# A change to a kernel

A Trainium2 kernel in raw Bass. Each change is traced through the code before it is run; then its result is given, and at the end why.

## The inputs

From the reference program:

~~~python
D_MODEL = 2048
BATCH = 1
SEQ = 512
DEPTH = 1
MIX_W = D_MODEL
ATT_W = MIX_W // 2
HEAD_DIM = 128
N_ATT_HEADS = ATT_W // HEAD_DIM
CONV_W = MIX_W // 4
CONV_TAPS = 3
POOL_W = MIX_W - ATT_W - CONV_W
POOL_WINDOWS = (2, 4, 8, 16)
POOL_GROUP = POOL_W // len(POOL_WINDOWS)
Q_BLOCK = 128
LN_EPS = 1e-5
DEEPNORM_ALPHA = (2 * DEPTH) ** 0.25
DEEPNORM_BETA = (8 * DEPTH) ** -0.25
IN_WIDTHS = (ATT_W, ATT_W, ATT_W, ATT_W, N_ATT_HEADS,
             CONV_W, CONV_W, CONV_W, CONV_W, POOL_W, POOL_W)
IN_W = sum(IN_WIDTHS)
IN_SPLITS = tuple(sum(IN_WIDTHS[:i + 1]) for i in range(len(IN_WIDTHS) - 1))
CHUNK = 64
D_MIX = D_MODEL
ATTN_WIDTH = D_MIX // 2
SSD_WIDTH = D_MIX - ATTN_WIDTH
ATTN_HEAD_DIM = 128
ATTN_Q_HEADS = ATTN_WIDTH // ATTN_HEAD_DIM
ATTN_KV_HEADS = 2
ROPE_THETA = 500000.0
ROPE_PARTIAL_DIV = 4
IDX_HEADS = 16
IDX_HEAD_DIM = 64
IDX_TOPK_MAX = 256
SSD_HEAD_DIM = 64
SSD_HEADS = SSD_WIDTH // SSD_HEAD_DIM
SSD_GROUPS = 4
SSD_STATE = 128
SSD_CONV = 4
def setup_inputs(seed=0):
    out = dict(first_inputs(seed))
    for name, value in second_inputs(seed + 1).items():
        if name != "x":
            out[name + "_2"] = value
    return out
def setup_inputs(seed=0):
    import zlib
    import numpy as np
    out = dict(_drawn_inputs(seed))
    spreads = {}
    factors = {'pool_scale': 4.027, 'conv_b_2': 8.0, 'd_skip_2': 2.692, 'ln_b_2': 5.569}
    for name, (base, spread) in spreads.items():
        noise = np.random.default_rng([zlib.crc32(name.encode()), seed]).standard_normal(out[name].shape)
        drawn = base * np.exp(spread * noise) if base else spread * noise
        out[name] = __import__('jax').numpy.asarray(drawn.astype(out[name].dtype))
    for name, factor in factors.items():
        out[name] = (out[name] * factor).astype(out[name].dtype)
    return out
~~~

## The kernel

This version passes the check below. Parts that the changes do not touch are left out, as marked.

~~~python
from contextlib import ExitStack, contextmanager
import concourse.bass as bass
from concourse import mybir
import numpy as np
P = 128
S = 512
D = 2048
QB = S // P
KT = D // P
UNIT = 1024
UK = UNIT // P
HEADS = 8
SSD_HEADS = 16
# ... lines 14 to 23 left out
T_CONV = T_HEAD1 + 4 * HEADS
T_POOL = T_CONV + 4 * 4
T_BACK1 = T_POOL + 2 * 4
T_MISC = T_BACK1 + 28
T_SSD = T_MISC + 1
T_IDX = T_SSD + 6 * GROUPS
T_KV = T_IDX + 8
T_HEAD2 = T_KV + 4
T_BACK2 = T_HEAD2 + 2 * HEADS
T_END = T_BACK2 + 16
ROUNDS = T_END // 2
HALF = D // 2
NORM_CUTS = [(0, 1024, D)] * (QB - 1) + [(0, 1024, 1536, D)]
STORED = [16 * QB, 16 * QB + 16 * (2 * QB + 1)]
# ... lines 38 to 43 stand in the diff
SPLIT = range(1, 40, 2)
STREAMED = {"A11": 0, "A12": 8, "S4": 16}
MADE_UNITS = {"A22": 0, "S2": 8, "S3": 16, "S1": 24}
MADE = 32
BLOCKS_OF = {"S3": ["C21", "C22"], "A22": ["C21"], "S2": ["C21", "C22", "C12"], "A11": ["C21", "C22", "C11", "C12"],
             "S1": ["C22", "C12"], "A12": ["C11"], "S4": ["C12"]}
FIRST_OF = {"C21": "S3", "C22": "S3", "C12": "S2", "C11": "A11"}
LAST_OF = {"C21": "A11", "C22": "S1", "C11": "A12", "C12": "S4"}
SUMMED = ["S3 0:4", "S3 4:8", "S2 0:4", "S2 4:7", "S2 7:8", "S1 0:4", "S1 4:8", "S4 0:4", "S4 4:8"]
CUT = ["S3 0:4", "S3 4:8", "S2 0:4", "S2 4:7", "S2 7:8", "S1 0:4", "S1 4:8", "S4 0:4", "S4 4:8"]
LEFT, RIGHT = slice(S // 2, S), slice(0, S // 2)
X_CUTS = [(0, 1), (1, 2)] + [(k, k + 2) for k in range(2, KT, 2)]
PC = {}
# ... lines 57 to 63 left out
        self.eng, self.sem, self.n, self.off = eng, sem, 0, 0
# ... lines 65 to 84 left out
def block_kernel(nc, x_t, x_rows, w_fg, stream, params, pool_w, ln1, ln2, rope_idx, rope_qk, out):
# ... lines 86 to 90 left out
    sums_dram = nc.dram_tensor("sums_dram", [MADE, P, UNIT], fp32, kind="Internal").ap()
    cum_dram = nc.dram_tensor("cum_dram", [HEADS, S], fp32, kind="Internal").ap()
    with ExitStack() as ctx:
        def sb(name, shape, dt=fp32):
            return ctx.enter_context(nc.sbuf_tensor(name, shape, dt))
        def sem(name):
            return ctx.enter_context(nc.semaphore(name))
# ... lines 98 to 102 left out
        raw = sb("raw", [P, 4, UNIT])
        w_hi = sb("w_hi", [P, 4, UNIT], fp32r)
        w_lo = sb("w_lo", [P, 4, UNIT], fp32r)
# ... lines 106 to 119 left out
        bias = sb("bias", [P, QB, S])
        probs = sb("probs", [P, QB, S])
        probsT_at = nc.sbuf_base
        probsT_at = nc.sbuf_base
        probsT = sb("probsT", [P, QB, S])
        wide_at = nc.sbuf_base
        wide = sb("wide", [P, D])
# ... lines 127 to 145 left out
        stats = sb("stats", [P, QB, 4, 6])
        mv = sb("mv", [P, QB, 2])
        rstd = sb("rstd", [P, QB, 2])
        top8 = sb("top8", [P, QB, 8])
        ea = sb("ea", [SSD_HEADS, 1])
        table_of = sb("table_of", [P, 1])
        late_hi = [nc.alloc_sbuf_tensor_at("late_hi0", [P, UNIT], fp32r, offset=kT_at),
                   nc.alloc_sbuf_tensor_at("late_hi1", [P, UNIT], fp32r, offset=vN_at)]
        late_lo = [nc.alloc_sbuf_tensor_at(f"late_lo{i}", [P, UNIT], fp32r, offset=raw_at + (2 + i) * 4 * UNIT) for i in range(2)]
        sum_hi = [nc.alloc_sbuf_tensor_at(f"sum_hi{i}", [P, UK, S // 2], fp32r, offset=a) for i, a in enumerate((kT_at, wide_at))]
# ... lines 156 to 166 stand in the diff
        k_hi = nc.alloc_sbuf_tensor_at("k_hi", [P, S], fp32r, offset=spare + 2 * 4 * S)
        k_lo = nc.alloc_sbuf_tensor_at("k_lo", [P, S], fp32r, offset=spare + 3 * 4 * S)
        pT_lo = nc.alloc_sbuf_tensor_at("pT_lo", [P, 3, S], fp32r, offset=spare + 4 * 4 * S)
        v_lo = nc.alloc_sbuf_tensor_at("v_lo", [P, 3, P], fp32r, offset=spare + 7 * 4 * S)
        v_hi = nc.alloc_sbuf_tensor_at("v_hi", [P, 3, P], fp32r, offset=kT_at + 4 * S)
        pT_hi = nc.alloc_sbuf_tensor_at("pT_hi", [P, 3, S], fp32r, offset=probsT_at)
        pT2_lo = [nc.alloc_sbuf_tensor_at(f"pT2_lo{j}", [P, S - P * j], fp32r, offset=wide_at + 4 * a)
                  for j, a in enumerate((0, S, 2 * S - P))]
        v2_lo = [nc.alloc_sbuf_tensor_at(f"v2_lo{g}", [P, 3, P], fp32r, offset=wide_at + 4 * (9 + 3 * g) * P) for g in range(2)]
        v2_hi = [nc.alloc_sbuf_tensor_at(f"v2_hi{g}", [P, 3, P], fp32r, offset=vN_at + 4 * S * g) for g in range(2)]
# ... lines 177 to 186 left out
        gamma = probsT[:, :, :].rearrange("p a b -> p (a b)")
        beta = wide[:, :]
        gamma1 = [kT[:, 0, :], kT[:, 1, :], rope_q[:, 0, :], rope_q[:, 1, :]]
        beta1 = [vN[:, 0, :, :].rearrange("p j n -> p (j n)"), vN[:, 1, :, :].rearrange("p j n -> p (j n)"), qT, vT]
        xdt = wide[:, 0:1024].rearrange("p (c f) -> p c f", c=QB)
        states = wide[:, 1024:2048].rearrange("p (c f) -> p c f", c=QB)
        resid = [bias, probs]
        fg_raw = vN[:, 0, 0, :].rearrange("p (k c) -> p k c", k=KT)
        def sum_src(part):
            name, k0, k1 = part[:2], int(part[3]), int(part[5])
            if name == "S1":
                return feats[:, k0:k1, RIGHT]
            if name == "S4":
# ... lines 200 to 203 left out
        def end_value(v):
            t = T_BACK2 + 14
            return 4 * (t // 2) + 2 * (t % 2) - 3 + LAST_ORDER.index(v)
        def row(r):
            return feats[:, 4 * r:4 * r + 4, :].rearrange("p a b -> p (a b)")
        def half_row(r, i):
            return row(r)[:, HALF * i:HALF * i + HALF]
        def norm_part(r, i):
            return row(r)[:, NORM_CUTS[r][i]:NORM_CUTS[r][i + 1]]
        rope_i = feats[:, 6:8, :]
        k_idx = vN[:, 1, :, :].rearrange("p j n -> p (j n)")
        blank = probs[:, 3, 0:P]
        XBC = [probs, feats]
        Z = [[probsT[:, 0, :], probsT[:, 1, :]], [feats[:, 4, :], feats[:, 5, :]]]
        LB = [rope_q[:, 0, :], rope_q[:, 1, :], vN[:, 0, :, :].rearrange("p j n -> p (j n)"), gate[:, :]]
        EB = [probsT[:, 3, :], qT[:, :], kT[:, 0, :], kT[:, 1, :]]
        SQ = [tmp[:, :], probsT[:, 2, :]]
        QI = [probs[:, 0, :], probs[:, 1, :], probs[:, 2, :], probs[:, 3, :], probsT[:, 0, :], probsT[:, 1, :],
              feats[:, 0, :], feats[:, 1, :]]
        RELU = [[vT, qT, gate], [bias[:, 0, :], vN[:, 0, :, :].rearrange("p j n -> p (j n)"), probsT[:, 3, :]]]
# ... lines 224 to 227 left out
        HALF_SETS = [B[0:2], B[2:4], [ACC[1], ACC[0]], [O, M]]
        SET_OF = [0, 1, 2, 3, 0, 1, 2, 3, 0, 1, 2, 3, 2, 3]
# ... lines 230 to 245 left out
        consts, waits_passed = sem("consts"), sem("waits_passed")
        plane_hi, planes_ready = sem("plane_hi"), sem("planes_ready")
        act_steps, dve_steps, pool_steps = sem("act_steps"), sem("dve_steps"), sem("pool_steps")
        fg_turn = sem("fg_turn")
        cum_ready, cum_turned = sem("cum_ready"), sem("cum_turned")
        cum_stored, cum_loaded = sem("cum_stored"), sem("cum_loaded")
        scores_done, logits_ready = sem("scores_done"), sem("logits_ready")
        probs_ready, probs_scaled = sem("probs_ready"), sem("probs_scaled")
        probs_turned, probsT_ready, pv_done = sem("probs_turned"), sem("probsT_ready"), sem("pv_done")
        feat_done = sem("feat_done")
# ... lines 256 to 262 stand in the diff
        resid_loaded = [sem("resid_loaded0"), sem("resid_loaded1")]
        ln_loaded, rows_taken = sem("ln_loaded"), sem("rows_taken")
        var_ready, root_ready, rstd_ready = sem("var_ready"), sem("root_ready"), sem("rstd_ready")
        rows_scaled = sem("rows_scaled")
        rest_normed, rows_summed = sem("rest_normed"), sem("rows_summed")
        rows_turned, rows_stored = sem("rows_turned"), sem("rows_stored")
        rest_scaled, act_scaled, bank_scaled = sem("rest_scaled"), sem("act_scaled"), sem("bank_scaled")
        ln1_loaded = [sem(f"ln1_loaded{db}") for db in range(4)]
        decay_kept, decay_loaded = sem("decay_kept"), [[sem(f"decay_loaded{of}{r}") for r in range(4)] for of in range(2)]
# ... lines 272 to 290 left out
        def _(sp):
            def load(m, s, made=0):
                sp.dma_start(raw[:, s, :], stream[at(4 * m + s - 2 - made), :, :].rearrange("u p n -> p (u n)"))\
                    .then_inc(raw_loaded[s], 16)
            def load_x(c):
                k0, k1 = X_CUTS[c]
                sp.dma_start(feats[:, k0:k1, :], x_t[:, k0:k1, :]).then_inc(x_loaded[c], 16)
            sp.dma_start(raw[:, 2, 0:S], stream[0:1, :, 0:S].rearrange("u p n -> p (u n)")).then_inc(half_loaded, 16)
            load_x(1)
            load_x(2)
            sp.dma_start(raw[:, 2, S:UNIT], stream[0:1, :, S:UNIT].rearrange("u p n -> p (u n)")).then_inc(raw_loaded[2], 16)
# ... lines 302 to 304 left out
            for c in range(5, len(X_CUTS)):
                load_x(c)
            load(1, 0)
            load(1, 1)
            sp.wait_ge(planes_ready, UK + 4)
            load(1, 2)
            load(1, 3)
            def load_next(m, s, made=0):
                sp.wait_ge(lo_ready, 4 * m + s - 7)
# ... lines 314 to 325 stand in the diff
                m, s = tile // 2, 2 * (tile % 2) + u
                n = 2 * (tile - T_BACK1) + u
                if n - 4 in SPLIT:
                    sp.wait_ge(split_ready, SPLIT.index(n - 4) + 1)
# ... lines 330 to 337 stand in the diff
                    k = first_pair + STREAMED[of] + 4 * pair + n % 4
                    src = stream[k:k + 1, :, :]
                else:
                    k = MADE_UNITS[of] + 4 * pair + n % 4
                    src = sums_dram[k:k + 1, :, :]
                sp.dma_start(raw[:, s, :], src.rearrange("u p n -> p (u n)")).then_inc(raw_loaded[s], 16)
            def load_decay(g, of, bufs):
                for r in range(4):
                    row = SSD_HEADS * of + 4 * g + r
                    sp.dma_start(bufs[r], decay_dram[row:row + 1, :].to_broadcast([P, S])).then_inc(decay_loaded[of][r], 16)
            m0, p0 = tile_at(T_SSD, 6)
            m_misc = tile_at(T_MISC, 0)[0]
            pair_tile = T_CONV + 7
            with sp.Fori(2, pair_tile // 2) as m:
# ... lines 352 to 360 stand in the diff
                load_next(m_misc, s, MADE)
            with sp.Fori(m_misc + 1, m0 + 2) as m:
                for s in range(4):
                    load_next(m, s, MADE)
            for g in range(GROUPS):
                for u in range(12):
                    if u == 2 * p0:
                        if g:
                            sp.wait_ge(ssd_mm, MM_STEPS * (g - 1) + 9)
                        else:
                            sp.wait_ge(decay_kept, 32)
# ... lines 372 to 375 left out
            with sp.Fori(m0 + 2 + 3 * GROUPS, ROUNDS) as m:
                for s in range(4):
                    load_next(m, s, MADE)
            sp.wait_ge(rows_stored, STORED[1])
        @block.gpsimd
        def _(pool):
# ... lines 382 to 395 left out
            def low_part(m, s, count=1):
                pool.wait_ge(hi_ready, 4 * m + s - 3)
                nc.gpsimd.tensor_sub(w_lo[:, s, :], raw[:, s, :], w_hi[:, s, :].bitcast(fp32)).then_inc(lo_ready, count)
# ... lines 399 to 419 left out
            low_parts(1, T_BACK1 // 2)
            low_part(T_BACK1 // 2, 0)
            low_part(T_BACK1 // 2, 1)
            for n in range(UNITS):
                tile = T_BACK1 + n // 2
# ... lines 425 to 437 left out
        def _(pe):
            def mm(o, a, b, start=True, stop=True, onto=False):
                return nc.tensor.matmul(o, a, b, start=start, stop=stop, skip_group_check=onto)
            def turn(o, a):
                k = a.shape[0]
                return nc.tensor.transpose(o, a, ident[0:k, 0:k])
            def project_first():
                parts = {0: 1, 4: 2, UK: 3}
                for e in range(KT):
                    u, k = divmod(e, UK)
# ... lines 448 to 455 left out
                    pe.wait_ge(planes_ready, e + 1)
# ... lines 457 to 466 left out
            def project(tile, acc_before, planes_cut=None, after={}):
# ... lines 468 to 470 left out
                for u in range(2):
                    s = 2 * p + u
                    pe.wait_ge(lo_ready, 4 * m + s - 3)
                    for k in range(UK):
                        e = u * UK + k
                        if planes_cut is not None:
                            pe.wait_ge(planes_ready, planes_cut(e))
# ... lines 478 to 485 left out
            def project_half(tile, half, acc_before=None, after_unit={}):
# ... lines 487 to 490 left out
                for u in range(2):
# ... lines 492 to 494 left out
                    for k in range(UK):
                        e = u * UK + k
                        if e % 4 == 0:
                            pe.wait_ge(planes_ready, 32 + 4 * (2 * half + 1) + e // 4 + 1)
# ... lines 499 to 506 left out
            def head_turn(a):
                for i in range(QB):
                    pe.wait_ge(probs_scaled, 4 * a + i + 1)
                    for j in range(i + 1):
                        last = turn(B[j][:, P * i:P * i + P], probs[:, i, P * j:P * j + P])
                last.then_inc(probs_turned, 1)
            def head_pv(a, g, dst=O):
# ... lines 514 to 518 left out
                mm(dst[:, S - P:S], vN[:, g, QB - 1, :], probsT[:, QB - 1, S - P:S], False, True).then_inc(pv_done, 1)
# ... lines 520 to 538 left out
            def attn_pv1(a):
                pe.wait_ge(v_ready, a + 1)
                if a:
                    pe.wait_ge(feat_done, a)
# ... lines 543 to 546 left out
                mm(O[:, S - P:S], vN[:, 0, QB - 1, :], probsT[:, QB - 1, S - P:S], False, True).then_inc(pv_done, 1)
# ... lines 548 to 573 left out
            project(tile_at(T_CONV, 0), T_CONV - 1)
            project(tile_at(T_CONV, 1), T_CONV)
            head_turn(a)
            project(tile_at(T_CONV, 2), T_CONV + 1)
            attn_pv1(a)
            project(tile_at(T_CONV, 3), T_CONV + 2)
            with pe.Fori(1, 4) as j:
                for t in range(4):
                    project(tile_at(T_CONV, t, j, 4), T_CONV + 4 * j + t - 1)
# ... lines 583 to 600 left out
            def left_side(of, e, i):
                if of[0] == "S":
                    return [sum_of(of, lo)[:, e, P * i:P * i + P] for lo in (False, True)]
                e += UK if of in ("A12", "A22") else 0
                rows = slice(P * i, P * i + P) if of == "A22" else slice(2 * P + P * i, 2 * P + P * i + P)
                return planes_hi[:, e, rows], planes_lo[:, e, rows]
            def unit_products(h, n, i):
                of, u, dst = HALVES[h][0], n % 4, HALF_SETS[SET_OF[h]][i][:, :]
                s = 2 * tile_at(T_BACK1, n // 2)[1] + n % 2
                for k in range(2):
                    hi, lo = w_hi[:, s, S * k:S * k + S], w_lo[:, s, S * k:S * k + S]
                    a_hi, a_lo = left_side(of, 2 * u + k, i)
# ... lines 613 to 616 left out
            def wait_unit(n):
                m, p = tile_at(T_BACK1, n // 2)
                if n in SPLIT:
                    pe.wait_ge(split_ready, SPLIT.index(n) + 1)
                else:
                    pe.wait_ge(lo_ready, 4 * m + 2 * p + n % 2 - 3)
            def project_sevens(after_unit):
                for h, (of, pair) in enumerate(HALVES):
                    if h == 2:
                        pe.wait_ge(acc_taken, T_BACK1)
                    if h == 3:
                        pe.wait_ge(feat_done, 16)
                    if h >= 4:
                        before = max(g for g in range(h) if SET_OF[g] == SET_OF[h])
                        pe.wait_ge(parts_taken, before + 1)
                    if h == len(HALVES) - 1:
                        break
                    for u in range(4):
                        n = 4 * h + u
                        wait_unit(n)
                        if of[0] == "S":
                            part = [c for c in CUT if c[:2] == of and int(c[3]) < 2 * u + 2][-1]
                            pe.wait_ge(sums_ready, CUT.index(part) + 1)
                        if of in ("A11", "A22"):
                            pe.wait_ge(planes_ready, 16 + (UK if of == "A22" else 0) + 2 * u + 2)
# ... lines 642 to 656 left out
            def project_back(blk, first, after_unit, after_row_block):
                for db in range(4):
                    if db >= 2:
                        pe.wait_ge(rows_taken, 4 * (db - 1))
                    for q in range(4 if db < 3 else 1):
                        m, p = tile_at(first, 4 * db + q)
                        for u in range(2):
                            s = 2 * p + u
                            pe.wait_ge(lo_ready, 4 * m + s - 3)
                            for k in range(2):
                                n = 4 * q + 2 * u + k
                                if db == 0:
                                    pe.wait_ge(planes_ready, 48 + n + 1)
# ... lines 670 to 688 left out
            def turn_rows(r, blocks=range(4)):
                pe.wait_ge(rows_scaled, r + 1)
                pe.wait_ge(rest_scaled, r + 1)
                for b in blocks:
                    if r == 0:
                        pe.wait_ge(parts_taken, 10)
                    elif r < 3 or b >= 2:
                        pe.wait_ge(planes_ready, 32 + 4 * (r - 1) + (b if r < 3 else b - 2) + 1)
# ... lines 697 to 709 left out
            def prepare():
                pe.wait_ge(prep_turn, 5)
                srcs = [cumT[:, :]] + [bias[0:SSD_HEADS, k, :] for k in range(4)]
# ... lines 713 to 842 left out
            pe.wait_ge(feat_done, a + 16)
            project_back(1, T_BACK2, {1: lambda: head_turn(a), 3: lambda: head_pv(a, 1, B[0])}, {})
        @block.scalar
        def _(act):
# ... lines 847 to 871 left out
            def take(tile, dst, count, func=ACT.Copy):
                m, p = tile
                act.wait_ge(unit_used, 4 * m + 2 * p + 2)
                signal(nc.scalar.activation(dst, ACC[p][:, :], func), acc_taken, count)
            def take_gate(tile, count):
                take(tile, gate[:, :], count, ACT.Silu)
            def load_table(func):
                step(nc.scalar.activation(table_of[:, :], ones[:, 0:1], func))
            def head_exps(a):
                for i in range(QB):
                    n = P * (i + 1)
                    act.wait_ge(logits_ready, 4 * a + i + 1)
                    signal(nc.scalar.activation(probs[:, i, 0:n], probs[:, i, 0:n], ACT.Exp, bias=nmax[:, i:i + 1],
# ... lines 885 to 890 left out
            def cut_early(blk, first, after_four=None):
                act.wait_ge(unit_used, 2 * first - 1)
                act.wait_ge(feat_done, 24 * blk + EARLY[blk])
# ... lines 894 to 916 left out
            for c, (k0, k1) in enumerate(X_CUTS):
# ... lines 918 to 920 left out
                if c == 2:
                    round_first(0, slice(S, UNIT), raw_loaded[2], 2)
                if c == 4:
                    round_first(1, slice(0, UNIT), raw_loaded[3], 3)
# ... lines 925 to 929 left out
            signal(nc.scalar.activation(xs, M[0:HEADS, :], ACT.Identity,
                                        bias=par[0:HEADS, PC["b_f"]:PC["b_f"] + 1]), acc_taken, 1)
# ... lines 932 to 937 left out
            signal(nc.scalar.activation(ls, ls, ACT.Ln, bias=1.0), fg_turn, 2)
# ... lines 939 to 956 left out
            for h in range(1, HEADS):
# ... lines 958 to 970 left out
                act.wait_ge(feat_done, h)
# ... lines 972 to 975 left out
            def conv_tiles(j):
                for k, dst in enumerate((qT[:, :], kT[:, 0, :], vT[:, :], gate[:, :])):
                    t = tile_at(T_CONV, k, j, 4)
                    turn_round(t)
                    if k == 0:
                        act.wait_ge(feat_done, HEADS + j)
                    take(t, dst, T_CONV + 4 * j + k + 1, ACT.Silu if k == 3 else ACT.Copy)
            for k, dst in enumerate((qT[:, :], kT[:, 0, :], vT[:, :], gate[:, :])):
                t = tile_at(T_CONV, k)
                turn_round(t)
                if k == 3:
                    act.wait_ge(feat_done, HEADS)
                take(t, dst, T_CONV + k + 1, ACT.Silu if k == 3 else ACT.Copy)
                if k == 1:
                    round_probs(HEADS - 1)
            act.wait_ge(feat_done, HEADS)
# ... lines 992 to 994 left out
            def cut_sum(part):
                name, k = part[:2], slice(int(part[3]), int(part[5]))
                if name == "S3":
                    act.wait_ge(pool_in, 3)
                if name == "S1":
                    act.wait_ge(unit_used, 2 * T_BACK1)
                if name == "S4":
                    act.wait_ge(unit_used, 2 * T_BACK1 + 8)
                act.wait_ge(planes_summed, SUMMED.index(part) + 1)
                signal(nc.scalar.activation(sum_of(name)[:, k, :], sum_src(part), ACT.Copy), sum_cut, CUT.index(part) + 1)
            def load_resid(rows_in, db):
                act.dma_start(resid[db % 2][:, :, :],
                              rows_in[:, S * db:S * db + S].rearrange("(m p) d -> p m d", p=P))\
                    .then_inc(resid_loaded[db % 2], 16)
            for n in range(4):
                t = tile_at(T_POOL, 2 * n)
                turn_round(t)
                act.wait_ge(feat_done, HEADS + 4 + n)
# ... lines 1013 to 1019 left out
                else:
                    cut_early(0, T_BACK1, lambda: round_unit(t[0] + 1, 2 * t[1]))
                take(t, padded[:, 16:16 + S], T_POOL + 2 * n + 2)
            def back_and_norm(blk, first, rows_in, after_cut):
# ... lines 1024 to 1026 left out
                def load_rows(r0, dst):
                    for r in (r0, r0 + 1):
                        act.dma_start(dst[r - r0], rows_in[P * r:P * r + P, :]).then_inc(resid_loaded[r0 // 2], 16)
                act.wait_ge(unit_used, 2 * first)
                if blk == 0:
                    round_back(3)
                    act.wait_ge(feat_done, 15)
                    for n in range(UK, 12):
                        cut_hi(n, 16 + n + 1)
                    round_back(4)
                    for n in range(12, 15):
                        cut_hi(n, 16 + n + 1)
                    round_back(5)
                    act.wait_ge(sums_stored, 64 * 8)
                    load_rows(0, [t[:, :, :].rearrange("p a b -> p (a b)") for t in resid])
                    round_back(6)
                    round_back(7)
                    round_back(8)
                    act.wait_ge(feat_done, 16)
                    cut_hi(KT - 1, 16 + KT)
                    for n in range(9, 44):
# ... lines 1048 to 1061 stand in the diff
                        if n == KT - 1:
                            turn_round(tile_at(first, 0))
                            turn_round(tile_at(first, 1))
                            act.wait_ge(feat_done, 16 * (blk + 1))
                        cut_hi(BACK_ORDER[blk][n], 16 + 32 * blk + n + 1)
                        if n in after_cut:
                            after_cut[n]()
                    act.wait_ge(rows_stored, STORED[0])
                    load_resid(rows_in, 0)
                    load_resid(rows_in, 1)
# ... lines 1072 to 1088 left out
                def root(r):
                    n = 4 * blk + r + 1
                    act.wait_ge(var_ready, n)
                    signal(nc.scalar.activation(rstd[:, r, 0:1], mv[:, r, 1:2], ACT.Sqrt, bias=EPS), root_ready, n)
                def scale_rows(r, part):
                    n = 4 * blk + r + 1
                    act.wait_ge(rstd_ready, n)
                    signal(nc.scalar.activation(part, part, ACT.Identity, bias=rstd[:, r, 1:2], scale=rstd[:, r, 0:1]),
# ... lines 1097 to 1102 left out
                def cut_turned(r, blocks=range(4)):
                    for b in blocks:
                        n, bank = 4 * r + b + 1, TURNED[r][b]
                        if b < 2:
                            act.wait_ge(rows_turned, n)
                            for k in range(4):
                                cols, e = bank[:, P * k:P * k + P], 4 * b + k
                                ins = nc.scalar.activation(cols, cols, ACT.Identity,
                                                           bias=par[:, PC["ln1_b"] + e:PC["ln1_b"] + e + 1],
# ... lines 1112 to 1118 left out
                def store_z(r):
                    act.wait_ge(rest_scaled, r + 1)
                    act.dma_start(h_rows[P * r:P * r + P, :], row(r)).then_inc(rows_stored, 16)
# ... lines 1122 to 1152 left out
            back_and_norm(0, T_BACK1, x_rows, {})
            SK = BACK_TILES
            act.wait_ge(planes_ready, 48)
            turn_round(tile_at(T_MISC, 0))
            R = [bias[0:SSD_HEADS, k, :] for k in range(4)]
# ... lines 1158 to 1160 left out
            signal(nc.scalar.activation(R[1], R[1], ACT.Ln, bias=1.0), prep_turn, 2)
# ... lines 1162 to 1172 left out
            def ssd_tile(it, k):
# ... lines 1174 to 1187 left out
                if it == GROUPS:
                    if k == 0:
                        act.wait_ge(feat_done, 16 + 2 * (it - 1))
                    take((m, p), QI[k], T_SSD - SK + n + 1)
                elif k >= 4:
                    if it >= 2:
                        act.wait_ge(feat_done, 16 + 2 * (it - 1))
# ... lines 1195 to 1201 left out
            def ssd_root(g):
                act.wait_ge(ssd_mm, squared(g))
                n = EXP_STEPS * g + 5
                signal(nc.scalar.activation(gT[:, :], M[:, :], ACT.Ln, bias=EPS, scale=1.0 / 256), ssd_exp, n)
# ... lines 1206 to 1243 left out
            act.wait_ge(feat_done, 16 + 2 * GROUPS)
# ... lines 1245 to 1271 left out
            def head_tiles2(h):
# ... lines 1273 to 1285 left out
                act.wait_ge(feat_done, 16 + 2 * GROUPS + h)
# ... lines 1287 to 1293 left out
        def _(dve):
# ... lines 1295 to 1305 left out
            def cut_lo(k, value):
                dve.wait_ge(plane_hi, value)
                signal(V.tensor_sub(planes_lo[:, k, :], feats[:, k, :], planes_hi[:, k, :].bitcast(fp32)),
                       planes_ready, value)
# ... lines 1310 to 1312 left out
            def logit_bias(a):
                dve.wait_ge(cum_loaded, 16 * (a + 1))
                for i in range(QB):
                    n = P * (i + 1)
                    step(stt(bias[:, i, 0:n], cum_rows[:, 0:n], cumN[:, i, at(a)], causal[:, S - n:S], SUB, ADD))
            def head_softmax(a):
                for i in range(QB):
                    n = P * (i + 1)
                    dve.wait_ge(scores_done, 4 * a + i + 1)
                    step(stt(probs[:, i, 0:n], B[i][:, 0:n], -SCALE, bias[:, i, 0:n], MULT, ADD))
                    signal(V.tensor_reduce(nmax[:, i:i + 1], probs[:, i, 0:n], AX, MIN), logits_ready, 4 * a + i + 1)
            def head_scale(a):
                for i in range(QB):
# ... lines 1326 to 1328 left out
                    signal(V.tensor_scalar(probs[:, i, 0:n], probs[:, i, 0:n], rinv[:, i:i + 1], None, MULT),
                           probs_scaled, 4 * a + i + 1)
            def head_finish(a, tile, count, gate_taken, src=O):
                dve.wait_ge(pv_done, a + 1)
                dve.wait_ge(acc_taken, gate_taken)
                signal(V.tensor_mul(feats[:, at(tile), :].rearrange("p a n -> p (a n)"), src[:, :], gate[:, :]),
                       feat_done, count)
            def take_v(count):
                dve.wait_ge(v_turned, count)
                dve.wait_ge(v_high, count)
                step(V.tensor_sub(v_lo[:, :, :].rearrange("p j n -> p (j n)"), M[:, 0:3 * P],
                                  v_hi[:, :, :].rearrange("p j n -> p (j n)").bitcast(fp32)))
                signal(V.tensor_copy(vN[:, 0, QB - 1, :], M[:, 3 * P:S]), v_ready, count)
# ... lines 1342 to 1345 left out
            def low_probs(a, low=lambda j: pT_lo[:, j, P * j:S]):
                dve.wait_ge(probs_turned, a + 1)
                step(V.tensor_copy(probsT[:, QB - 1, S - P:S], B[QB - 1][:, S - P:S]))
# ... lines 1349 to 1365 left out
            first_low(0, slice(S, UNIT), 2)
            for k in range(4, UK):
                cut_lo(k, k + 1)
            first_low(1, slice(0, UNIT), 3)
# ... lines 1370 to 1373 left out
            for j in range(1, 4):
                step(V.tensor_copy(probs[0:HEADS, j, :], M[32 * j:32 * j + HEADS, :]))
            dve.wait_ge(acc_taken, 1)
            for j in range(1, 4):
                step(V.tensor_add(xs, xs, probs[0:HEADS, j, :]))
            signal(stt(ls, xs, -1.0, xs, MULT, MIN), fg_turn, 1)
            dve.wait_ge(consts, 1)
            step(V.memset(probs[0:HEADS, 0, :], 1.0))
            dve.wait_ge(fg_turn, 2)
            step(stt(xs, xs, 0.0, ls, MIN, SUB))
            signal(V.tensor_tensor_scan(cumT[0:HEADS, :], probs[0:HEADS, 0, :], xs, 0.0, MULT, ADD), cum_ready, 1)
# ... lines 1385 to 1401 left out
            low_probs(a)
            head_finish(a, a, a + 1, T_HEAD1 + 4 * a + 4)
            def conv_mixer(j):
                dve.wait_ge(acc_taken, T_CONV + 4 * j + 4)
                step(V.tensor_mul(padded[:, 16:16 + S], kT[:, 0, :], vT[:, :]))
                step(V.tensor_scalar(tmp[:, :], padded[:, 14:14 + S], col("conv_w", 3 * j), None, MULT))
                for c in (1, 2):
                    step(stt(tmp[:, :], padded[:, 14 + c:14 + c + S], col("conv_w", 3 * j + c), tmp[:, :], MULT, ADD))
                step(V.tensor_mul(tmp[:, :], tmp[:, :], qT[:, :]))
# ... lines 1411 to 1432 stand in the diff
                    dve.wait_ge(plane_hi, 16 + n + 2)
                    V.tensor_sub(planes_lo[:, k, cols], feats[:, k, cols], planes_hi[:, k, cols].bitcast(fp32)).then_inc(planes_ready, 2)
                    dve.wait_ge(planes_ready, 16 + n + 2)
            def sum_planes(part):
                name, k0, k1 = part[:2], int(part[3]), int(part[5])
                a11, a21 = feats[:, k0:k1, LEFT], feats[:, k0:k1, RIGHT]
                a12, a22 = feats[:, UK + k0:UK + k1, LEFT], feats[:, UK + k0:UK + k1, RIGHT]
                s3, s2 = (sum_x[i][:, k0:k1, :] for i in (1, 0))
                if name == "S3":
                    ins = V.tensor_sub(s3, a11, a21)
                elif name == "S2":
                    ins = V.tensor_add(s2, s2, a22) if k0 == 7 else V.tensor_sub(s2, a22, s3)
                elif name == "S1":
                    ins = V.tensor_add(a21, a21, a22)
                else:
                    step(V.tensor_add(a11, a11, a12))
                    ins = V.tensor_sub(a11, a11, a21)
                signal(ins, planes_summed, SUMMED.index(part) + 1)
            def read_half(h, rows=range(2), value=None):
                of, pair = HALVES[h]
                for i in rows:
                    for block in BLOCKS_OF[of]:
                        r, db = i + (2 if block[1] == "1" else 0), 2 * pair + (block[2] == "2")
                        whole = feats[:, 4 * r + db, :]
                        kept = whole if r >= 2 else resid[r][:, db, :]
                        dst, bank = whole if LAST_OF[block] == of else kept, HALF_SETS[SET_OF[h]][i][:, :]
                        if FIRST_OF[block] == of:
                            ins = stt(dst, kept, ALPHA, bank, MULT, ADD)
                        else:
                            ins = V.tensor_add(dst, kept, bank)
                        if i == rows[-1] and block == BLOCKS_OF[of][-1]:
                            signal(ins, parts_taken, value or h + 1)
                        else:
                            step(ins)
                        if LAST_OF[block] == of:
                            step(V.bn_stats(stats[:, r, db, :], whole))
                            if of == "S1" and pair:
                                row_known(r)
            def row_known(r):
                signal(V.bn_aggr(mv[:, r, :], stats[:, r, :, :]), var_ready, r + 1)
            def half_done(h):
                dve.wait_ge(unit_used, 2 * T_BACK1 + 4 * (h + 1))
            def less_last():
                step(V.tensor_sub(sum_x[0][:, 7:8, :], feats[:, 7:8, RIGHT], feats[:, 7:8, LEFT]))
            def low_sum(part):
                name, k, n = part[:2], slice(int(part[3]), int(part[5])), CUT.index(part) + 1
                dve.wait_ge(sum_cut, n)
                signal(V.tensor_sub(sum_of(name, True)[:, k, :], sum_src(part), sum_of(name)[:, k, :].bitcast(fp32)), sums_ready, n)
            def split_low(n):
                tile = T_BACK1 + n // 2
                s = 2 * (tile % 2) + n % 2
                dve.wait_ge(hi_ready, 4 * (tile // 2) + s - 3)
                signal(V.tensor_sub(w_lo[:, s, :], raw[:, s, :], w_hi[:, s, :].bitcast(fp32)), split_ready, SPLIT.index(n) + 1)
            for of in SUMMED[:3]:
                sum_planes(of)
            less_last()
            bufs = [wide[:, 0:16 + S], wide[:, 16 + S:2 * (16 + S)]]
            for b in bufs:
                step(V.memset(b[:, 0:16], 0.0))
            for n, g in enumerate((3, 2, 1, 0)):
                w = 2 << g
                if g == 0:
                    cut_pairs(0, UK)
                    split_low(3)
                dve.wait_ge(acc_taken, T_POOL + 2 * n + 2)
                src = padded
                for lev in range(g + 1):
                    dst = bufs[lev % 2] if g else last_buf
                    sh = 1 << lev
                    step(V.tensor_add(dst[:, 16:16 + S], src[:, 16:16 + S], src[:, 16 - sh:16 - sh + S]))
                    src = dst
# ... lines 1504 to 1517 stand in the diff
                    for of in CUT[:4]:
                        low_sum(of)
            split_low(7)
            cut_pairs(12, KT)
            def back_and_norm(blk, first):
                def take_sevens():
                    dve.wait_ge(resid_loaded[0], 32)
                    half_done(0)
# ... lines 1526 to 1554 stand in the diff
                        if h < 8:
                            split_low(4 * h + 9)
                    half_done(9)
                    read_half(9)
                    scales(0)
                    scale_rest(0)
                    scales(1)
                    scale_rest(1)
                    scale_turned(0)
                    cut_turned(0)
                    half_done(10)
                    read_half(10)
                    scale_turned(1)
                    cut_turned(1)
                    half_done(11)
                    read_half(11)
                    half_done(12)
                    read_half(12)
                    dve.wait_ge(rows_summed, 1)
                    read_half(13, [0], 14)
# ... lines 1575 to 1577 left out
                    half_done(13)
                    read_half(13, [1], 15)
# ... lines 1580 to 1623 left out
                def cut_turned(r, blocks=range(4)):
                    for b in blocks:
                        n = 32 + 4 * r + b + 1
                        dve.wait_ge(plane_hi, n)
                        signal(V.tensor_sub(planes_lo[:, 4 * b:4 * b + 4, P * r:P * r + P],
                                            TURNED[r][b][:, :].rearrange("p (k n) -> p k n", k=4),
                                            planes_hi[:, 4 * b:4 * b + 4, P * r:P * r + P].bitcast(fp32)),
                               planes_ready, n)
                def finish_resid(db):
                    dve.wait_ge(resid_loaded[db % 2], 16 * (2 * blk + db // 2 + 1))
# ... lines 1634 to 1651 left out
            back_and_norm(0, T_BACK1)
# ... lines 1653 to 1670 left out
            R = [bias[0:SSD_HEADS, k, :] for k in range(4)]
# ... lines 1672 to 1704 left out
            def conv_tile(n):
                it, k = divmod(n, 6)
# ... lines 1707 to 1773 left out
            def ssd_normed(g):
                dve.wait_ge(ssd_exp, EXP_STEPS * g + 6)
                for t in range(2):
                    signal(stt(feats[:, HEADS + 2 * g + t, :], Z[g % 2][t], col("norm_w", 2 * g + t), gT[:, :],
                               MULT, MULT), feat_done, 17 + 2 * g + t)
            def sum_scores(t, blocks=range(1, QB)):
                for i in blocks:
                    for half in range(2):
# ... lines 1782 to 1785 left out
                        if t == 0 and half == 0:
                            ins = V.tensor_scalar(bias[:, i, 0:w], relu, wi, None, MULT)
                        else:
                            ins = stt(bias[:, i, 0:w], relu, wi, bias[:, i, 0:w], MULT, ADD)
# ... lines 1790 to 1799 left out
            for it in range(1, GROUPS + 1):
# ... lines 1801 to 1821 left out
                if it == 1:
                    dve.wait_ge(rope_i_loaded, 16)
                    rope(k_idx, k_idx, 64, rope_i, swap8, None, 0, bias[:, 0, :])
# ... lines 1825 to 1854 left out
            for i in range(1, QB):
                step(V.memset(bias[0:64, i, P * i + 64:P * i + P], INADMISSIBLE))
# ... lines 1857 to 1877 left out
            for r in range(TOPK // 8):
# ... lines 1879 to 1887 left out
                for i in range(1, QB):
# ... lines 1889 to 1891 left out
                    V.max(top8[:, i, :], bias[:, i, 0:n]).then_inc(keys_found, 1)
                for i in range(1, QB):
                    n = P * (i + 1)
                    dve.wait_ge(keys_found, 3 * r + i)
                    V.match_replace(bias[:, i, 0:n], top8[:, i, :], bias[:, i, 0:n], TAKEN).then_inc(keys_taken, 1)
            dve.wait_ge(keys_taken, 3 * (TOPK // 8))
            for i in range(1, QB):
                n = P * (i + 1)
                step(V.tensor_scalar(bias[:, i, 0:n], bias[:, i, 0:n], TAKEN, BIG, ALU.not_equal, MULT))
            step(V.memset(bias[:, 0, 0:P], 0.0))
            step(V.memset(bias[0:64, 0, 64:P], BIG))
# ... lines 1903 to 1945 left out
def tile_units(w, cols):
# ... lines 1947 to 1949 left out
    return t.reshape(2, UK, P, P).transpose(0, 2, 1, 3).reshape(2, P, UNIT)
def back_units(w, order):
    w = w.reshape(KT, P, 4, S)[np.asarray(order)]
    return w.reshape(KT // 2, 2, P, 4, S).transpose(3, 0, 2, 1, 4).reshape(32, P, UNIT)
def kernel(**inputs):
# ... lines 1955 to 1984 left out
    def put(name, x):
        par[:x.shape[0], PC[name]:PC[name] + x.shape[1]] = x
# ... lines 1987 to 1999 left out
    arrays = {
# ... lines 2001 to 2003 left out
        "stream": np.concatenate(tiles),
# ... lines 2005 to 2012 left out
    args = [nc.dram_tensor(f"in_{n}", v.shape, _mybir.dt.from_np(v.dtype), kind="ExternalInput").ap()
# ... lines 2014 to 2018 left out
~~~

## The check

Each version is built for the chip and then run in the instruction-level simulator with its race detector on. The run must end, and the outputs must be finite and agree with the reference within bounds. A version can fail by a data race, a semaphore race, a deadlock, NaN or inf, wrong values, a read of memory that it has not written, or a refusal by the build. The simulator fills memory that was never written with NaN and refuses most reads of bytes that still belong to an earlier tile.

## Change 1, to the kernel above

~~~diff
--- before.py
+++ after.py
@@ -38,6 +38,8 @@
 LAST_ORDER = [6, 4, 7, 5]
 ROW_UNITS = [[2, 3, 4, 6, 5, 7], [2, 3, 4, 6, 7, 5]]
 BACK_TILES = 28
+STORES_AT = [T_CONV + 9 + 2 * t for t in range(6)] + [T_CONV + 20, T_BACK1 + 1]
+LOADS_AT = [T_CONV + 10 + 2 * t for t in range(5)] + [T_CONV + 21]
 SEVEN = ["S3", "A22", "S2", "A11", "S1", "A12", "S4"]
 HALVES = [(of, pair) for of in SEVEN for pair in range(2)]
 UNITS = 4 * len(HALVES)
@@ -156,11 +158,14 @@
         sum_lo = [nc.alloc_sbuf_tensor_at(f"sum_lo{i}", [P, UK, S // 2], fp32r, offset=a) for i, a in enumerate((qT_at, probsT_at))]
         sum_x = [nc.alloc_sbuf_tensor_at(f"sum_x{i}", [P, UK, S // 2], fp32, offset=a) for i, a in enumerate((qT_at, probsT_at))]
         SUM_BUF = {"S3": 1, "S2": 0, "S4": 1}
+        pair_units = [[t[:, 2 * i:2 * i + 2, :].rearrange("p a b -> p (a b)") for t in (bias, probs) for i in range(2)],
+                      [probsT[:, 2 * i:2 * i + 2, :].rearrange("p a b -> p (a b)") for i in range(2)]
+                      + [wide[:, UNIT * i:UNIT * i + UNIT] for i in range(2)]]
+        PAIR_BUF = [0, 1, 0, 1, 0, 1, 0, 0]
         def sum_of(name, lo=False):
             if name == "S1":
                 return (planes_lo if lo else planes_hi)[:, 0:UK, RIGHT]
             return (sum_lo if lo else sum_hi)[SUM_BUF[name]][:, :, :]
-        pair_units = [t[:, 2 * i:2 * i + 2, :].rearrange("p a b -> p (a b)") for t in (bias, probs) for i in range(2)]
         spare = feats_at + HEADS * 4 * S
         q_hi = nc.alloc_sbuf_tensor_at("q_hi", [P, S], fp32r, offset=spare)
         q_lo = nc.alloc_sbuf_tensor_at("q_lo", [P, S], fp32r, offset=spare + 4 * S)
@@ -256,7 +261,8 @@
         qk_hi, qk_ready, v_high, pT_high = sem("qk_hi"), sem("qk_ready"), sem("v_high"), sem("pT_high")
         k2_high, k2_ready, q2_high, q2_ready = sem("k2_high"), sem("k2_ready"), sem("q2_high"), sem("q2_ready")
         v_turned, v_ready = sem("v_turned"), sem("v_ready")
-        pair_loaded, sums_made, sums_stored = sem("pair_loaded"), sem("sums_made"), sem("sums_stored")
+        pair_loaded = [sem("pair_loaded0"), sem("pair_loaded1")]
+        sums_made, sums_stored = sem("sums_made"), sem("sums_stored")
         planes_summed, sum_cut, sums_ready, parts_taken = sem("planes_summed"), sem("sum_cut"), sem("sums_ready"), sem("parts_taken")
         split_ready = sem("split_ready")
         pool_in, pool_done = sem("pool_in"), sem("pool_done")
@@ -314,12 +320,14 @@
                 load(m, s, made)
             first_pair = 2 * T_BACK1 - 2
             def load_pair(t):
-                sp.wait_ge(feat_done, HEADS) if t == 0 else sp.wait_ge(sums_stored, 64 * t)
-                for src, dst in zip((first_pair, stream.shape[0] - 8, first_pair + 8, first_pair + 16), pair_units):
-                    sp.dma_start(dst, stream[src + t:src + t + 1, :, :].rearrange("u p n -> p (u n)")).then_inc(pair_loaded, 16)
+                b = PAIR_BUF[t]
+                before = max([g for g in range(t) if PAIR_BUF[g] == b], default=-1)
+                sp.wait_ge(sums_stored, 64 * (before + 1)) if before >= 0 else sp.wait_ge(feat_done, HEADS)
+                for src, dst in zip((first_pair, stream.shape[0] - 8, first_pair + 8, first_pair + 16), pair_units[b]):
+                    sp.dma_start(dst, stream[src + t:src + t + 1, :, :].rearrange("u p n -> p (u n)")).then_inc(pair_loaded[b], 16)
             def store_sums(t):
                 sp.wait_ge(sums_made, t + 1)
-                for of, src in zip(("S2", "S1", "A22", "S3"), pair_units):
+                for of, src in zip(("S2", "S1", "A22", "S3"), pair_units[PAIR_BUF[t]]):
                     k = MADE_UNITS[of] + t
                     sp.dma_start(sums_dram[k:k + 1, :, :].rearrange("u p n -> p (u n)"), src).then_inc(sums_stored, 16)
             def load_back(tile, u):
@@ -330,8 +338,8 @@
                 if n < 0:
                     load_next(m, s)
                     return
-                if n == 0:
-                    sp.wait_ge(sums_stored, 64 * 8)
+                if n in (0, 4):
+                    sp.wait_ge(sums_stored, 64 * (7 if n == 0 else 8))
                 sp.wait_ge(lo_ready, 4 * m + s - 7)
                 of, pair = HALVES[n // 4]
                 if of in STREAMED:
@@ -352,9 +360,13 @@
                 for s in range(4):
                     load_next(m, s)
             for tile in range(pair_tile, T_MISC):
-                t, store = divmod(tile - pair_tile, 2)
-                if t < 8:
-                    store_sums(t) if store else load_pair(t)
+                if tile == pair_tile:
+                    load_pair(0)
+                    load_pair(1)
+                if tile in STORES_AT:
+                    store_sums(STORES_AT.index(tile))
+                if tile in LOADS_AT:
+                    load_pair(2 + LOADS_AT.index(tile))
                 load_back(tile, 0)
                 load_back(tile, 1)
             for s in (2, 3):
@@ -1048,14 +1060,16 @@
                         round_back(n)
                         if n == 11:
                             cut_sum("S2 7:8")
-                        if n == 13:
+                        if n == 17:
                             cut_sum("S1 0:4")
                             cut_sum("S1 4:8")
-                        if n == 15:
+                        if n == 20:
+                            act.wait_ge(planes_ready, 32)
+                            act.wait_ge(planes_summed, len(SUMMED))
+                            load_rows(2, [row(2), row(3)])
+                        if n == 21:
                             cut_sum("S4 0:4")
                             cut_sum("S4 4:8")
-                            act.wait_ge(planes_ready, 32)
-                            load_rows(2, [row(2), row(3)])
                 else:
                     act.wait_ge(feat_done, 16 * blk + 15)
                     for n in range(EARLY[1], KT):
@@ -1411,22 +1425,25 @@
                 signal(V.tensor_mul(feats[:, at(HEADS + j), :].rearrange("p a n -> p (a n)"), tmp[:, :], gate[:, :]),
                        feat_done, HEADS + j + 1)
             def sum_pair(u):
-                dve.wait_ge(pair_loaded, 64 * (u + 1))
-                b11, b12, b21, b22 = pair_units
+                b = PAIR_BUF[u]
+                dve.wait_ge(pair_loaded[b], 64 * (PAIR_BUF[:u].count(b) + 1))
+                b11, b12, b21, b22 = pair_units[b]
                 step(V.tensor_sub(b22, b22, b12))
                 step(V.tensor_sub(b12, b12, b11))
                 step(V.tensor_add(b11, b11, b22))
                 signal(V.tensor_sub(b21, b21, b11), sums_made, u + 1)
             conv_mixer(0)
             sum_pair(0)
-            conv_mixer(1)
             sum_pair(1)
             sum_pair(2)
-            conv_mixer(2)
+            conv_mixer(1)
             sum_pair(3)
             sum_pair(4)
+            conv_mixer(2)
+            sum_pair(5)
+            sum_pair(6)
             conv_mixer(3)
-            sum_pair(5)
+            dve.wait_ge(sums_stored, 64 * 6)
             def cut_pairs(start, end):
                 for n in range(start, end, 2):
                     k, cols = slice(n, n + 2), LEFT if n < UK else slice(0, S)
@@ -1504,14 +1521,14 @@
                 step(stt(tmp[:, :], src[:, 16:16 + S], 1.0 / w, padded[:, 16:16 + S], MULT, SUB))
                 step(V.tensor_mul(tmp[:, 0:w - 1], src[:, 16:16 + w - 1], par[:, PC["inv_count"]:PC["inv_count"] + w - 1]))
                 signal(V.tensor_sub(tmp[:, 0:w - 1], tmp[:, 0:w - 1], padded[:, 16:16 + w - 1]), pool_in, n + 1)
+                if n == 0:
+                    sum_pair(7)
                 if g == 0:
                     split_low(5)
                     cut_pairs(UK, 12)
                 dve.wait_ge(pool_done, n + 1)
                 signal(stt(feats[:, 12 + n, :], O[:, :], col("pool_scale", g), pool_gate, MULT, MULT),
                        feat_done, 12 + n + 1)
-                if n < 2:
-                    sum_pair(6 + n)
                 if n == 2:
                     sum_planes("S2 4:7")
                     split_low(1)
@@ -1526,29 +1543,37 @@
                     read_half(0)
                     split_low(9)
                     sum_planes("S2 7:8")
+                    half_done(1)
+                    split_low(11)
+                    low_sum("S2 7:8")
+                    read_half(1)
+                    split_low(13)
                     sum_planes("S1 0:4")
                     sum_planes("S1 4:8")
-                    half_done(1)
-                    split_low(11)
-                    read_half(1)
-                    low_sum("S2 7:8")
-                    split_low(13)
-                    sum_planes("S4 0:4")
-                    sum_planes("S4 4:8")
                     half_done(2)
                     split_low(15)
                     read_half(2)
-                    low_sum("S1 0:4")
+                    sum_planes("S4 0:4")
                     split_low(17)
-                    low_sum("S1 4:8")
+                    sum_planes("S4 4:8")
                     half_done(3)
                     split_low(19)
                     read_half(3)
+                    low_sum("S1 0:4")
+                    split_low(21)
+                    low_sum("S1 4:8")
+                    half_done(4)
+                    split_low(23)
+                    dve.wait_ge(resid_loaded[1], 32)
+                    read_half(4)
                     low_sum("S4 0:4")
-                    split_low(21)
+                    split_low(25)
+                    half_done(5)
+                    split_low(27)
+                    read_half(5)
                     low_sum("S4 4:8")
-                    dve.wait_ge(resid_loaded[1], 32)
-                    for h in range(4, 9):
+                    split_low(29)
+                    for h in range(6, 9):
                         half_done(h)
                         split_low(4 * h + 7)
                         read_half(h)
~~~

### Trace

1. The diff, hunk by hunk.
 - STORES_AT and LOADS_AT: with T_POOL = T_CONV+16 and T_BACK1 = T_CONV+24, stores 0..7 fall at T_CONV+9, 11, 13, 15, 17, 19, 20, 25 and loads 2..7 at T_CONV+10, 12, 14, 16, 18, 21.
 - `pair_units`: a second set over `probsT` and `wide`; PAIR_BUF = [0,1,0,1,0,1,0,0].
 - `pair_loaded` becomes two semaphores; `sums_stored` stays one.
 - `load_pair`/`store_sums` pick a set; the load waits for the last store of that set.
 - `load_back`: waits 448 at n = 0 and 512 at n = 4.
 - SP loop: the new schedule.
 - ACT: S1 cuts at n = 17, rows 2 and 3 loaded at n = 20, S4 cuts at n = 21.
 - DVE: `sum_pair` reordered, a new wait `sums_stored >= 64 * 6`, pair 7 inside pool n = 0, and the S1/S4 sums and low parts moved among the halves.

2. Shapes. `probsT[:, 2*i:2*i+2, :]` is 2 x 512 = 1024 floats, and `wide[:, 1024*i:...]` is 1024 floats. Each matches one `[P, UNIT]` stream unit. Both are SBUF, legal for DMA and VectorE. No allocation grows.

3. Is set 1 free when load 1 starts at T_CONV+7? `sp.wait_ge(feat_done, HEADS)` gives 8, and `head_finish` of head 7 follows `pv_done` on DVE, so the last printed `probsT` read is over. `wide` has no printed reader between there and the pool's `bufs`. Any head-phase use of it in left-out lines cannot be judged.

4. Do two loads share a count? Set 0 carries loads 0, 2, 4, 6, 7. DVE waits for 64, 128, 192, 256, 320 there. Load 2 follows store 0, which follows `sums_made` 1, signalled after DVE's wait for 64. Load 7 likewise follows store 6. Set 1 has loads 1, 3, 5, waits 64, 128, 192, with the same chain. Closed by the split semaphores.

5. SP's waits on `sums_stored`. Load 2 at +10 waits for 64 with only store 0 issued. Load 4 at +14 waits for 192 with stores 0..2 issued. Load 6 at +18 has before = 4 and waits for 320 with stores 0..4 issued. Load 7 at +21 waits for 448 with stores 0..6 issued. n = 0 at +24 repeats 448 before store 7, and n = 4 at +26 waits for 512. Each of these counts is the sum of all stores issued so far, so each is exact.

6. DVE's new wait is `dve.wait_ge(sums_stored, 64 * 6)`, after `conv_mixer(3)`. It guards `sum_planes("S3 0:4")`, which writes `sum_x[1]` over `probsT`, and the memsets of `bufs` in `wide`; both belong to set 1, last stored by store 5. Question: are stores 0..5 the only increments that can be out when the wait is evaluated? Store 6 follows at tile +20 and needs `sums_made >= 7`. DVE signals that in `sum_pair(6)`, which stands before `conv_mixer(3)` and so before the wait. On SP, between store 5 (+19) and store 6 (+20) stand only `load_back(+19, 0)` and `(+19, 1)`. There n is negative, so they are `load_next`, waiting on `lo_ready` for tile +17.

7. Could tile +17's low parts depend on the DVE wait? GpSimd's `low_part` waits for `hi_ready`. The printed `round_unit(t[0] + 1, 2 * t[1])` shows ACT rounding two tiles ahead, so +17 belongs with `turn_round` of +15. That call stands before the take of +15, which `conv_mixer(3)` itself needs. The body of `turn_round` is left out, but this placement puts it upstream of the wait. Nothing printed holds store 6 until DVE has passed 384, and nothing makes it wait for store 5.

8. Values: with stores 0..4 landed the count is 320. Store 5 adds four times 16 and so does store 6. If three DMAs of store 5 have landed (368) and early engine completions of its fourth DMA and of store 6 add 16, the count is 384 while one set 1 buffer is still being read. The DMA page of the Trainium skill says completion is not FIFO per issuing engine, and that two DMAs in flight on one semaphore can pass a wait early by filling each other's count. Both stores are on SP's queue, which therefore gives no order. The wait can be met by different increments. The overwrite of `probsT` or `wide` behind it would be the follow-on data race.

9. Deadlock of the DVE order. `sum_pair(2)` now precedes `conv_mixer(1)`: load 2 at +10 follows `load_back(+9)`, needing low parts of +7, rounded around tile +5. ACT reaches it after `feat_done` 9, given by `conv_mixer(0)`. `sum_pair(4)` needs load 4 at +14, hence low parts of +11 and `feat_done` 10 from `conv_mixer(1)`. `sum_pair(6)` needs load 6 at +18, low parts of +15, and `feat_done` 11 from `conv_mixer(2)`. `sum_pair(7)` needs load 7 at +21, low parts of +18, rounded before ACT's wait for `feat_done` 12. No cycle.

10. Store 7 at T_BACK1+1 follows only units n = 0 and 1; ACT's wait for 512 comes after `round_back(5)`. Unit 5 is loaded at +26 after SP's own 512, and store 7 needs only pair 7, done in pool n = 0. It proceeds.

11. The moved ACT work. At n = 17 ACT needs S1's `planes_summed`, made before `half_done(2)` with nothing beyond unit 13 required. At n = 20 it needs all 9 sums; DVE makes S4 4:8 after `split_low(17)`, whose high part precedes n = 20. DVE then needs hi 21 only after `read_half(3)`. No cycle.

12. Rows 2 and 3 overwrite `feats[:, 8:16]`. The S1 and S4 sums that read those planes are ordered by `planes_summed >= len(SUMMED)`, the low planes by `planes_ready >= 32`. The first reader of the new rows is `read_half(4)` (S2 has C12, r = 2 and 3), behind `resid_loaded[1] >= 32`. `low_sum("S4 4:8")` reads `feats` LEFT before `read_half(6)` writes finished C21 blocks. This closes.

13. Weighing. Capacity, shapes, load counts and the sevens' reordering close. What stays open is DVE's wait for 384 on a semaphore that store 6 may be raising alongside store 5. It is an ordering fault whatever the landing times, and it precedes the data race it would permit. The forecast is a semaphore race on `sums_stored`, reported at that wait.

Verdict before the run: it fails with a semaphore race (chance of passing: 22 in 100).

### Result

The version failed with a semaphore race.

~~~text
SemaphoreRace: DVE (I-11267) waits for semaphore $160 sums_stored >= 384, which can be met by SP (I-257) (incremented it to 336), SP (I-258) (incremented it to 352), SP (I-259) (incremented it to 368), SP (I-260) (incremented it to 384) and also by SP (I-266) (incremented it to 400), SP (I-267) (incremented it to 416), SP (I-268) (incremented it to 432), SP (I-269) (incremented it to 448): on hardware the wait may pass after either.
~~~

## Trying a fix

Step 8 found this fault: DVE's wait for 384 on `sums_stored` counts SP's I-257 to I-260, store 5, while I-266 to I-269, store 6, are ordered after neither. SP must see 384 before issuing store 6; that needs no further semaphore and leaves every count unchanged.

~~~diff
--- before.py
+++ after.py
@@ -328,4 +328,6 @@
             def store_sums(t):
                 sp.wait_ge(sums_made, t + 1)
+                if t == 6:
+                    sp.wait_ge(sums_stored, 64 * t)
                 for of, src in zip(("S2", "S1", "A22", "S3"), pair_units[PAIR_BUF[t]]):
                     k = MADE_UNITS[of] + t
~~~

At SP's new wait only stores 0 to 5 have been issued, so 384 means all have landed, and store 6 is ordered after the increments that DVE counts. Store 5 needs nothing later, so no cycle arises. Loads 2 to 7 already wait for exact totals, and 448 and 512 stay as they were. The remaining risk is a fault hidden behind the first: a left-out user of `wide` or `probsT`, or the moved work in the sevens. Chance of passing: 77 in 100.

The patched version passed the check.

The pass bears out the cause and the order. The patch cures it: store 6 is now issued only after store 5 has landed, so no later increment can stand in for a missing one. It gives up the overlap of those two stores and holds SP's loads behind the wait, an order that the buffers themselves do not need. The patched version was not run on a chip.

## Why change 1 failed

A count of at least N names a set of stores only if any increment beyond that set is ordered after the wait, or after the increments that the wait counts; the race detector's message applies this rule. Before the change, each `load_pair(t)` with t above 0 waited for `64 * t`, so no store could be issued before the one ahead of it had landed.

On a chip, an early pass could let `probsT` or `wide` be overwritten while store 5 still reads it, and put wrong weight sums in `sums_dram` (not run).

The trace in hindsight. The forecast was right. Steps 6 and 8 decided it: store 6 can be issued before DVE's wait, and its increments can fill in for store 5's.

Step 7 leaned on the left-out body of `turn_round`; the message confirms its conclusion that store 6 can be out at the wait. Step 3 left head-phase use of `wide` open. The patched version keeps set 1 in the same place and ends clean in the simulator, which supports that placement. It also supports the no-cycle findings of steps 9 to 11: DVE's and ACT's order is unchanged, and SP gained one wait.

To carry over. When a change double-buffers DMA stores but keeps one completion semaphore, list for every wait which stores may already be issued beyond the one it names. If a later store can be issued before the wait passes, and its issue is not ordered after the earlier store's increments, the count does not identify the buffer.
